# A change to a kernel

A Trainium2 kernel in raw Bass. Each change is traced through the code before it is run; then its result is given, and at the end why.

## The inputs

From the reference program:

~~~python
D_MODEL = 1024
BATCH = 1
SEQ = 512
DEPTH = 1
PLE_DIM = 256
D_MIX = D_MODEL
W_GRP = D_MIX // 4
N_HEADS_GRP = 4
HEAD_DIM = W_GRP // N_HEADS_GRP
GMLP_CHUNK = 128
RGLRU_CONV = 4
RGLRU_C = 8.0
HGRN_CHUNK = 64
POOL_WINDOWS = (2, 4, 8, 16)
D_FF = 2816
FFN_CONV = 3
EPS = 1e-6
COLS_A = 2 * W_GRP
COLS_B = 2 * W_GRP
COLS_C = 4 * W_GRP
COLS_D = W_GRP
OFF_B = COLS_A
OFF_C = OFF_B + COLS_B
OFF_D = OFF_C + COLS_C
D_PROJ = OFF_D + COLS_D
DEPTH_2 = 2
HEAD_DIM_2 = 64
ATTN_Q_HEADS = 8
ATTN_KV_HEADS = 2
ATTN_GROUP = ATTN_Q_HEADS // ATTN_KV_HEADS
ATTN_WIDTH = ATTN_Q_HEADS * HEAD_DIM_2
ATTN_KV_WIDTH = ATTN_KV_HEADS * HEAD_DIM_2
WINDOW = 128
ATTN_BLOCK = 128
RWKV_HEADS = 8
RWKV_WIDTH = RWKV_HEADS * HEAD_DIM_2
DECAY_LORA = 64
ICLR_LORA = 64
GATE_LORA = 128
RWKV_SIZES = (RWKV_WIDTH, RWKV_WIDTH, RWKV_WIDTH, DECAY_LORA, ICLR_LORA, GATE_LORA)
RWKV_COLS = sum(RWKV_SIZES)
RWKV_LN_EPS = 64e-5
RET_HEADS = 8
RET_WIDTH = RET_HEADS * HEAD_DIM_2
RET_CHUNK = 128
def setup_inputs(seed=0):
    out = dict(first_inputs(seed))
    for name, value in second_inputs(seed + 1).items():
        if name != "x":
            out[name + "_2"] = value
    return out
def setup_inputs(seed=0):
    import zlib
    import numpy as np
    out = dict(_drawn_inputs(seed))
    spreads = {}
    factors = {'a_ln_g': 8.0,
     'a_ln_b': 7.787,
     'b_ba': 8.0,
     'b_bx': 8.0,
     'c_norm_g': 5.286,
     'norm2_g': 2.71,
     'norm3_g': 26.327,
     'attn_q_norm_g_2': 8.0,
     'attn_k_norm_g_2': 8.0,
     'attn_sinks_2': 147.906,
     'rwkv_w2_2': 8.0,
     'rwkv_a0_2': 3.614,
     'rwkv_k_k_2': 7.183,
     'rwkv_k_a_2': 5.912,
     'rwkv_lnx_g_2': 6.065,
     'rwkv_lnx_b_2': 5.984,
     'norm2_g_2': 2.706}
    for name, (base, spread) in spreads.items():
        noise = np.random.default_rng([zlib.crc32(name.encode()), seed]).standard_normal(out[name].shape)
        drawn = base * np.exp(spread * noise) if base else spread * noise
        out[name] = jnp.asarray(drawn.astype(out[name].dtype))
    for name, factor in factors.items():
        out[name] = (out[name] * factor).astype(out[name].dtype)
    return out
~~~

## The kernel

This version passes the check below. Parts that the changes do not touch are left out, as marked.

~~~python
from contextlib import ExitStack
import numpy as np
import concourse.bass as bass
from concourse import mybir
F32, F32R, U32 = mybir.dt.float32, mybir.dt.float32r, mybir.dt.uint32
ACT, ALU = mybir.ActivationFunctionType, mybir.AluOpType
AX = mybir.AxisListType
P = 128
T = 512
NT = T // P
D = 1024
DC = D // P
LAYERS = 2
HD = 64
CH = 64
FFC = 2816 // P
# ... lines 17 to 20 left out
LINE, START = 512, 128
# ... lines 22 to 27 left out
V_MU, V_W0, V_A0, V_KK, V_KA, V_RK, V_LNG, V_LNB, V_GQ, V_GK, V_SINK = 0, 14, 18, 22, 26, 30, 34, 38, 42, 43, 44
# ... lines 29 to 31 left out
def shape_constants():
# ... lines 33 to 39 left out
    half = HD // 2
# ... lines 41 to 52 left out
    row, col = (i % CH)[:, None], np.arange(CH)[None, :]
# ... lines 54 to 57 left out
    lev = [(i[:, None] // (2 * m) == i[None, :] // (2 * m)) & (i[:, None] % (2 * m) < m) & (i[None, :] % (2 * m) >= m)
           for m in (1, 2, 4, 8, 16, 32, 64)]
# ... lines 60 to 79 left out
def build(nc, dram, out):
    ctx = ExitStack()
    with ctx:
        at = [16512]
# ... lines 84 to 100 left out
        K = {}
# ... lines 102 to 119 left out
        at[0] = base
# ... lines 121 to 123 left out
        at[0] = base
        for name, shape in RETAT:
            K[name], _ = place(name, shape)
        at[0] = max(end, at[0])
        z_rw, rw_at = place("z_rw", (14, T), line=START)
# ... lines 129 to 143 left out
        rw = {}
        for name, shape in (("kk", (T,)), ("sq", (T,)), ("kp", (T,)), ("a", (T,)), ("Lr", (T,)), ("Dl", (T,)), ("eM", (T,)),
                            ("bon", (T,)), ("AR", (NT, 3, P)), ("tokV", (NT, P)), ("tokK", (NT, P)), ("AW", (NT, 2, 2, HD)),
                            ("SCB", (2, NT, 3, CH)), ("SCK", (2, NT, 2, CH)), ("G", (2, NT, CH)),
                            ("T", (NT, 2, P)), ("TL", (2, 2, NT, CH)), ("AU", (2, NT, 2, HD)), ("pc", (2, NT, 2)), ("stay", (14,)), ("end", (8,)), ("centre", (P,))):
            if name in ("kk", "bon", "TL"):
                over, size = {"kk": ("X", (2, NT, CH)), "bon": ("Y", (2, NT, CH)), "TL": ("S", (2 * NT, HD))}[name]
# ... lines 151 to 153 left out
        at[0] = scratch
# ... lines 155 to 163 left out
        at[0] = mixer
        rt = {}
        for name, shape in (("t1", (4, P)), ("t2", (4, P)), ("qr", (4, P)), ("kr", (4, P)), ("qx", (4, P)),
                            ("kz", (T,)), ("vt", (T,)), ("R", (4, P)), ("ST", (2, 4, P)), ("sq", (4, P)),
# ... lines 168 to 170 left out
        at[0] = mixer
# ... lines 172 to 175 left out
        at[0] = max(end_rt, at[0])
        an["k"], _ = place("an_k", (2, P + T))
        assert at[0] <= 229376, at[0]
        at[0] = mixer
# ... lines 180 to 182 left out
        an["sq"], _ = place("an_sq", (T,))
        an["ones"], _ = place("an_ones", (P,), F32R)
# ... lines 185 to 190 stand in the diff
        w_split = [sem(f"w_split{s}") for s in range(2)]
        w_half = [sem(f"w_half{s}") for s in range(2)]
# ... lines 193 to 204 left out
        s1 = {n: sem("b1_" + n) for n in (
            "z", "vT", "iev", "act1", "vn", "wm", "sv", "conv", "ri", "sig", "la", "ea", "mlt", "scan", "hx", "rh", "hl", "qs", "lv",
            "ex", "qk", "sc", "scev", "sca", "free", "ed", "edx", "kh", "qe", "khT", "khv", "o", "kv", "st", "on", "os", "osq", "pool", "dwy", "sqr",
            "gel", "sil")}
        s2 = {n: sem("rw_" + n) for n in (
            "z", "lora_in", "wa", "sig", "kks", "L", "exp", "nrm_in", "nrm", "rn", "root", "pk", "ops", "tr", "tok",
            "sc", "scev", "g1", "tl", "y", "yi", "g", "xt", "gev", "w", "wev", "au", "auev", "tq", "tev", "qev", "dd", "y0", "st",
            "yo", "gd", "ysq", "yvar", "yroot", "gate", "done")}
        s3 = {n: sem("rt_" + n) for n in (
            "z", "sw", "vT", "rot", "sc", "kz", "vt", "o", "osb", "osum", "root", "silu", "done")}
        s4 = {n: sem("an_" + n) for n in (
            "sq", "ss", "root", "kn", "kc", "sc", "mx", "p", "pn", "pT", "pTe", "o", "done")}
# ... lines 217 to 223 left out
        def mid(ap, n):
            return ap.unsqueeze(1).to_broadcast([ap.shape[0], n, ap.shape[1]])
        def r3(ap, k):
            return ap.rearrange("p (a b) -> p a b", a=k)
# ... lines 228 to 292 left out
        def _(pool):
# ... lines 294 to 356 left out
            top, low, both = slice(0, HD), slice(HD, P), slice(0, P)
# ... lines 358 to 390 left out
            with pool.Fori(0, LAYERS) as l:
# ... lines 392 to 400 left out
                    nc.gpsimd.tensor_tensor(rw["TL"][:, lev % 2].rearrange("p h n t -> p (h n) t"), tl,
                                            K["lev"][:, lev:lev + 1, :].to_broadcast([P, 8, CH]), ALU.mult)
                    pool.drain()
                    pool.sem_inc(s2["tl"], 1)
                def next_operands(j):
# ... lines 406 to 409 left out
                    nc.gpsimd.tensor_tensor(rw["bon"][:], rw["kp"][:], rw["Dl"][:], ALU.mult)
                    pool.drain()
                    nc.gpsimd.tensor_tensor(rw["kp"][:], rw["kp"][:], rw["eM"][:], ALU.mult)
                    pool.wait_ge(s2["exp"], l * 8 + 2 * j + 2)
                    pool.sem_inc(pool_turn, 1)
                    R = rw["AR"][:, :, 1 + j % 2, :]
# ... lines 416 to 452 left out
        def _(pe):
# ... lines 454 to 458 left out
            def mm(o, a, b, first, last, shared=False):
                return nc.tensor.matmul(o, a, b, start=first, stop=last, skip_group_check=shared)
# ... lines 461 to 617 left out
            for lev in range(8):
                pe.wait_ge(s1["qk"], lev + 1)
                for half in range(2):
# ... lines 621 to 634 left out
                    last.then_inc(s1["sc"], 1)
                    count += 1
                if lev == 0:
                    pe.wait_ge(s1["z"], 7)
                    pe.wait_ge(s1["sig"], 1)
# ... lines 640 to 648 left out
                            last = nc.tensor.transpose(o, z[:, 8 + j, n * P:(n + 1) * P], K["ident"][:])
# ... lines 650 to 664 left out
            for j in range(2):
                for n in range(1, NT):
                    sl = slice(n * P, (n + 1) * P)
# ... lines 668 to 744 left out
            for l in range(LAYERS):
                I = B1_PAIRS + l * LAYER_PAIRS
                def after(name, j, k, per):
                    pe.wait_ge(s2[name], l * 4 * per + j * per + k)
                    pe.sem_inc(pe_turn, 1)
# ... lines 750 to 765 left out
                both = [(0, 0), (1, 1), (0, 1), (1, 0)]
                corners = [(0, 0), (0, 1), (1, 0), (1, 1)]
                half = [slice(0, HD), slice(HD, P)]
                def chunk(n, c):
                    return slice(n * P + c * CH, n * P + (c + 1) * CH)
                def col(n):
                    return slice(n * CH, (n + 1) * CH)
                def other(p, c):
# ... lines 774 to 780 stand in the diff
                    to, frm, at = bank[k // 2], rw[("sq", "bon")[k // 2]], slice(k % 2 * 2 * P, (k % 2 + 1) * 2 * P)
                    last = head_sums(to[:, at], frm[:, at])
                    if k % 2:
                        last.then_inc(s2["nrm"], 1)
# ... lines 785 to 793 stand in the diff
                    R = 1 + j % 2
                    fills = iter(FILLS[min(j, 1)])
                    passes = 0
                    def fill():
                        nonlocal passes
                        k = next(fills)
                        while k:
                            s, lo = passes // 24, passes % 24
                            n = min(k, 24 - lo)
# ... lines 803 to 852 stand in the diff
                            after("wev", j, 1, 1)
                            lora(j + 1)
                        elif lev == 4 and j > 0:
                            if j < 3:
                                after("sig", j + 1, 1, 1)
# ... lines 858 to 862 left out
                        for n in range(NT):
                            for p, c in corners:
                                h = other(p, c)
                                last = mm(bank[3 + p][half[c], col(n)], Y[h, p, n, :], G[h, p, n, :], True, True)
                        last.then_inc(s2["g"], 2)
                        fill()
# ... lines 869 to 872 left out
                    for n in range(NT):
                        for p, c in corners:
                            h = other(p, c)
                            last = mm(bank[p][half[c], n * P:(n + 1) * P], G[h, p, n, :],
                                      AW[h, n, p].rearrange("p a b -> p (a b)"), True, True)
                    last.then_inc(s2["au"], 1)
                    fill()
                    after("auev", j, 2, 2)
                    for n in range(NT):
                        for p, c in both:
                            last = mm(bank[c][half[p], n * P:(n + 1) * P], AU[half[c], p, n, 0, :],
                                      SCB[half[c], p, n, 1:3, :].rearrange("p a b -> p (a b)"), True, True)
# ... lines 885 to 902 stand in the diff
                    after("qev", j, 1, 1)
                    after("y0", j, 1, 1)
                    if j < 3:
                        sums(j + 1, 0)
                        sums(j + 1, 1)
                    for i in range(1, 2 * NT):
# ... lines 909 to 925 stand in the diff
                    late(0, I, xg, full, xg_ready, DC * (2 * l + 3), early=True)
                    stats(2 * l + 5)
# ... lines 928 to 954 left out
                def key_sums():
# ... lines 956 to 960 left out
                    for n in range(NT):
                        last = nc.tensor.transpose(bank[5][:, n * P:(n + 1) * P], z_at[:, 5, n * P:(n + 1) * P], K["ident"][:])
# ... lines 963 to 981 left out
                def after(sems, name, n, k=1, per=1):
                    pe.wait_ge(sems[name], (l * NT + n) * per + k)
                    pe.sem_inc(pe_turn, 1)
                def values(n):
# ... lines 986 to 988 left out
                    for j in range(4):
                        last = nc.tensor.transpose(bank[5][:, j * P:(j + 1) * P], z_rt[:, 12 + j, n * P:(n + 1) * P], K["ident"][:])
                    last.then_inc(s3["vT"], 1)
                def attend(n):
                    after(s4, "kc", n)
                    for j in range(4):
                        for p in range(2):
                            r = slice(p * HD, (p + 1) * HD)
# ... lines 997 to 999 left out
                    last.then_inc(s4["sc"], 1)
                for n in range(NT):
# ... lines 1002 to 1010 left out
                    for j in range(4):
                        for p in range(2):
                            r = slice(p * HD, (p + 1) * HD)
# ... lines 1014 to 1016 left out
                    if n < NT - 1:
                        for j in range(4):
                            last = nc.tensor.transpose(bank[4][:, j * P:(j + 1) * P], rt["kr"][:, j, :], K["ident"][:])
                    last.then_inc(s3["sc"], 1)
# ... lines 1021 to 1024 left out
                    if n > 0:
                        for j in range(4):
                            js = slice(j * P, (j + 1) * P)
                            mm(to[:, js], rt["R"][:, j, :], rt["qx"][:, j, :], j == 0, False, True)
# ... lines 1029 to 1087 left out
        def _(dve):
# ... lines 1089 to 1091 left out
            def tt(o, a, b, op=ALU.mult):
                return v.tensor_tensor(o, a, b, op)
# ... lines 1094 to 1205 left out
            tt(K["ws"][:], K["ws"][:], mid(K["causal"][:], 4)).then_inc(s1["wm"], 1)
# ... lines 1207 to 1215 left out
            def col(k):
                return vec[:, k:k + 1]
# ... lines 1218 to 1236 left out
            dve.wait_ge(s1["sig"], 1)
# ... lines 1238 to 1266 left out
            def chosen(lev):
                for half in range(2):
                    dve.wait_ge(s1["sc"], 2 * lev + half + 1)
# ... lines 1270 to 1471 left out
            with dve.Fori(0, LAYERS) as l:
# ... lines 1473 to 1478 left out
                v.scalar_tensor_tensor(rw["centre"][:], K["headones"][:], -1.0 / HD, K["ident"][:], ALU.mult, ALU.add)
                def shifted(i, s, j):
                    h, zj = bank[2 + s], z_rw[:, j, :]
# ... lines 1482 to 1487 left out
                def after(name, j, k, per):
                    dve.wait_ge(s2[name], l * 4 * per + j * per + k)
# ... lines 1490 to 1492 left out
                def in_chunks(ap):
                    return ap.rearrange("p (i t) -> p i t", t=CH)
                kk, sq, kp, ra, Lr, Dl, eM, bon = (rw[k][:] for k in ("kk", "sq", "kp", "a", "Lr", "Dl", "eM", "bon"))
                A_ = rw["AR"][:, :, 0, :]
                def decays(j, step):
                    zr, zk = z_rw[:, j, :], z_rw[:, 4 + j, :]
                    if step == 1:
                        after("sig", j, 1, 1)
# ... lines 1501 to 1503 left out
                    elif step == 2:
                        tt(eM, Lr, eM, ALU.subtract)
                        v.tensor_scalar(rw["end"][:], in_chunks(Lr)[:, :, CH - 1], -DECAY, None, ALU.mult)
                        say("L")
                    elif step == 4:
                        after("sig", j, 1, 1)
                        dve.sem_inc(dve_turn, 1)
                        v.tensor_scalar(kp, ra, -1.0, pcol(V_KA + j, 1), ALU.add, ALU.mult)
                        dve.drain()
                    elif step == 5:
                        v.scalar_tensor_tensor(kp, kp, 1.0, zk, ALU.add, ALU.mult)
                        dve.drain()
                    elif step == 6:
                        v.scalar_tensor_tensor(bon, zr, pcol(V_RK + j, 1), kp, ALU.mult, ALU.mult)
                        say("nrm_in")
                def normal(j):
                    zk = z_rw[:, 4 + j, :]
                    after("yroot", j, 1, 1)
                    dve.sem_inc(dve_turn, 1)
                    v.scalar_tensor_tensor(zk, zk, pcol(V_LNG + j, 1), bank[0][:], ALU.mult, ALU.mult)
                    dve.drain()
                    v.scalar_tensor_tensor(zk, zk, pcol(V_LNB + j, 1), z_rw[:, j, :], ALU.add, ALU.add)
                    dve.drain()
# ... lines 1527 to 1533 stand in the diff
                    dve.drain()
                def low(j):
                    tt(y1_lo[:, j, :], z_rw[:, 4 + j, :], bits(y1_hi[:, j, :]), ALU.subtract)
# ... lines 1537 to 1542 left out
                def first_operands():
                    R = rw["AR"][:, :, 1, :]
                    after("exp", 0, 2, 2)
                    after("nrm", 0, 2, 2)
                    tt(bon, kp, Dl)
                    tt(R, r3(z_rw[:, 0, :], NT), R)
                    dve.drain()
                    tt(kp, kp, eM)
# ... lines 1551 to 1554 left out
                def negated(j):
                    v.scalar_tensor_tensor(A_, r3(bank[0][:], NT), -1.0, A_, ALU.mult, ALU.mult)
# ... lines 1557 to 1559 left out
                def operands(j):
                    if j > 0:
                        dve.wait_ge(s2["pk"], l * 3 + j)
                    tt(Dl, bank[0][:], Dl)
                    tt(eM, bank[0][:], eM)
                    say("ops")
                def bonus(j):
                    after("nrm", j, 2, 2)
                    tt(z_rw[:, j, :], bank[1][:], z_rw[:, 8 + j, :])
                    say("ops")
                def rwkv_pair(j):
                    F = I + 2 * j
# ... lines 1572 to 1578 stand in the diff
                        tt(rw["SCB"][:, p, :, 0:2, :].rearrange("p n s t -> p n (s t)"), r3(bank[3 + p][:], NT), mid(K["rwmask"][:], NT))
                        say("scev")
                    raw = [r3(bank[3 + p][:], NT)[:, :, 0:CH] for p in range(2)]
                    for p in range(2):
                        tt(raw[p], raw[p], mid(K["lev"][:, 0, :], NT))
                    dve.drain()
                    first = [rw["G"][:, 0].rearrange("p n t -> p (n t)"), rw["AU"][:].rearrange("p h n s t -> p (h n s t)")[:, 0:NT * CH]]
                    for p in range(2):
                        tt(r3(first[p], NT), raw[p], mid(K["ident64"][:], NT), ALU.add)
                    dve.drain()
# ... lines 1589 to 1603 stand in the diff
                        elif lev == 4 and j < 3:
                            decays(j + 1, 1)
                        elif lev == 5:
# ... lines 1607 to 1610 left out
                        if lev < 5:
                            after("g", j, 2 * lev, 10)
                            dve.sem_inc(dve_turn, 1)
# ... lines 1614 to 1622 stand in the diff
                    after("au", j, 1, 1)
                    v.tensor_copy(rw["AU"][:, 1].rearrange("p n s t -> p (n s t)"), bank[1][:])
                    say("auev")
                    if j < 3:
# ... lines 1627 to 1633 stand in the diff
                        rc = rw["AR"][:, :, 1 + j % 2, c * CH:(c + 1) * CH]
                        tt(rc, rc, r3(bank[c][:], NT)[:, :, 0:HD], ALU.add)
                    say("qev")
                    for i in range(1, 2 * NT - 1):
                        n, c = i // 2, i % 2
# ... lines 1639 to 1645 stand in the diff
                        elif j < 3 and i != 3:
                            {1: norms, 4: keys_hat, 5: negated, 6: rated}[i](j + 1)
# ... lines 1648 to 1680 left out
                def turned_queries(n):
                    ns = slice(n * P, (n + 1) * P)
                    cosn, sinn = mid(K["cos"][:, ns], 4), mid(K["sin"][:, ns], 4)
# ... lines 1684 to 1689 left out
                def rotated_keys(n):
                    ns = slice(n * P, (n + 1) * P)
                    tt(rt["t1"][:], tile_of(z_rt, 4, 4, n), mid(K["cos"][:, ns], 4))
                    tt(rt["t2"][:], turned[:, 4:8, :], mid(K["sin"][:, ns], 4))
# ... lines 1694 to 1732 left out
                def gate(i, first):
# ... lines 1734 to 1742 left out
                ms(rt["R"][:])
                dve.drain()
                dve.sem_inc(s3["z"], 1)
                def after(sems, name, n, k=1, per=1):
                    dve.wait_ge(sems[name], (l * NT + n) * per + k)
# ... lines 1748 to 1854 left out
        def _(act):
            def fn(o, i, f, **kw):
                return nc.scalar.activation(o, i, f, **kw)
# ... lines 1858 to 1921 left out
            last.then_inc(s1["sig"], 1)
# ... lines 1923 to 1929 left out
            fn(m1["tf"][:], m1["tf"][:], ACT.Ln, bias=1.0).then_inc(s1["sil"], 1)
# ... lines 1931 to 1969 left out
            for b in range(2):
                last = fn(z[:, 16 + b, :], bank[4 + b][:], ACT.Copy)
# ... lines 1972 to 1975 left out
            for j in range(2):
                last = fn(sml[:, 56 + 4 * j:60 + 4 * j], r3(m1["td"][:, j, 0:T], NT)[:, :, P - 1], ACT.Exp)
# ... lines 1978 to 1980 left out
            for lev, at in ((5, 8), (6, 24)):
# ... lines 1982 to 1985 left out
                for j in range(2):
                    fn(low[j], mids[j], ACT.Copy, scale=-1.0)
# ... lines 1988 to 1990 left out
                for j in range(2):
                    for b in range(k):
                        t0 = 2 * m * b
                        fn(e[:, j, t0:t0 + m], m1["td"][:, j, t0:t0 + m], ACT.Exp, scale=-1.0, bias=m1["td"][:, j, t0 + m - 1:t0 + m])
                        last = fn(e[:, j, t0 + m:t0 + 2 * m], m1["td"][:, j, t0 + m:t0 + 2 * m], ACT.Exp, bias=low[j][:, b:b + 1])
                last.then_inc(s1["hl"], 1)
            def corners_of(lev):
                m = 1 << lev
                for half in range(2):
                    act.wait_ge(s1["sc"], 2 * lev + half + 1)
                    for p in range(2):
                        for r in range(0, P, 2 * m):
                            last = fn(att[r:r + m, half, p, :, r + m:r + 2 * m], r3(bank[2 * half + p][r:r + m, :], 4)[:, :, r + m:r + 2 * m], ACT.Copy)
# ... lines 2004 to 2007 left out
            for n in range(NT - 1):
                last = fn(states(n), bank[4 + n // 2][:, (n % 2) * 2 * P:(n % 2 + 1) * 2 * P], ACT.Copy)
# ... lines 2010 to 2019 left out
            for j in range(2):
                act.wait_ge(s1["on"], j + 1)
                fn(m1["ta"][:, j, :], bank[j][:], ACT.Ln, scale=1.0 / HD, bias=K["eps"][:, 0:1])
# ... lines 2023 to 2040 left out
            for j in range(PE_PAIRS):
# ... lines 2042 to 2046 left out
                fn(ffn["act"][:], ffn["t"][:], ACT.Sigmoid).then_inc(h_act, 1)
# ... lines 2048 to 2059 left out
            with act.Fori(0, LAYERS) as l:
# ... lines 2061 to 2064 left out
                fn(z_rw[0:HD, 12, :], z_rw[0:HD, 12, :], ACT.Tanh)
                fn(z_rw[:, 13, :], z_rw[:, 13, :], ACT.Sigmoid).then_inc(s2["lora_in"], 1)
                vec2 = K["vec2"]
                def after(name, j, k, per):
                    act.wait_ge(s2[name], l * 4 * per + j * per + k)
                    act.sem_inc(act_turn, 1)
                def vcol(k):
                    return vec2[:, k:k + 1]
# ... lines 2073 to 2079 stand in the diff
                def exponentials(j):
                    after("L", j, 2, 2)
                    fn(rw["AR"][:, :, 0, :], r3(rw["eM"][:], NT), ACT.Exp, scale=-DECAY)
                    act.drain()
                    fn(rw["eM"][:], rw["Lr"][:], ACT.Exp, scale=DECAY)
                def to_end(j):
                    for i in range(8):
                        at = slice(i * CH, (i + 1) * CH)
                        last = fn(rw["Dl"][:, at], rw["Lr"][:, at], ACT.Exp, scale=DECAY, bias=rw["end"][:, i:i + 1])
                    last.then_inc(s2["exp"], 1)
                def swapped(p, src):
                    G = rw["G"][:, p].rearrange("p n t -> p (n t)")
                    if p == 0:
                        last = fn(G, src, ACT.Copy)
                    else:
                        for c in range(2):
                            last = fn(G[(1 - c) * HD:(2 - c) * HD, :], src[c * HD:(c + 1) * HD, :], ACT.Copy)
                    last.then_inc(s2["gev"], 1)
                def read_out(j):
# ... lines 2099 to 2105 stand in the diff
                    fn(rw["AR"][:, :, 1 + j % 2, :], r3(rw["Lr"][:], NT), ACT.Exp, scale=-DECAY).then_inc(s2["exp"], 1)
                def key_root(j):
                    after("rn", j, 1, 1)
                    rsqrt(bank[0][:], bank[0][:], 1).then_inc(s2["root"], 1)
                def turn(n):
                    for g in range(4):
                        to, frm = slice(g * HD // 2, (g + 1) * HD // 2), slice((g ^ 1) * HD // 2, ((g ^ 1) + 1) * HD // 2)
                        last = fn(turned[to, :, :], tile_of(z_rt, 0, 8, n)[frm, :, :], ACT.Copy)
                    last.then_inc(s3["sw"], 1)
                def squared_out(j):
                    fn(rw["sq"][:], z_rw[:, 4 + j, :], ACT.Square).then_inc(s2["ysq"], 1)
# ... lines 2117 to 2119 left out
                def rwkv_pair(j):
                    if j > 0:
                        read_out(j - 1)
                    else:
# ... lines 2124 to 2138 stand in the diff
                        squared_out(j - 1)
# ... lines 2140 to 2146 stand in the diff
                                after("xt", j, 2 * (lev - 1) + p + 1, 8)
                            else:
                                after("g", j, 2 * (lev - 1) + p + 1, 10)
                            swapped(p, bank[3 + p][:, 0:T // 2])
# ... lines 2151 to 2157 stand in the diff
                        elif lev == 4 and j > 0:
                            spread(j - 1)
                    after("au", j, 1, 1)
                    fn(rw["AU"][:, 0].rearrange("p n s t -> p (n s t)"), bank[0][:], ACT.Copy).then_inc(s2["auev"], 1)
# ... lines 2162 to 2164 left out
                    for c in range(2):
                        for p in range(2):
                            rows = slice(p * HD, (p + 1) * HD)
                            last = fn(rw["T"][rows, :, c, rows], r3(bank[c][rows, :], NT)[:, :, HD:P], ACT.Copy)
# ... lines 2169 to 2188 left out
                def gate_sigmoid(i):
                    act.wait_ge(o_gate, l * O_PAIRS + i + 1)
                    act.sem_inc(act_turn, 1)
                    fn(ffn["act"][:], ffn["t"][:], ACT.Sigmoid).then_inc(o_sig, 1)
                def root_of(count, pairs):
                    act.wait_ge(s4["ss"], AT_PAIRS * l + count)
                    act.sem_inc(act_turn, 1)
                    for o, b in pairs:
                        fn(o, bank[b][:], ACT.Ln, scale=1.0 / HD, bias=K["eps"][:, 0:1])
# ... lines 2198 to 2204 left out
                def query_squares(i):
# ... lines 2206 to 2209 left out
                    for c in (2 * i, 2 * i + 1):
                        last = fn(an["hi"][:, c, :], bank[c][:], ACT.Copy)
# ... lines 2212 to 2221 left out
                fn(z_at[:, 5, :], bank[5][:], ACT.Copy).then_inc(s4["root"], 1)
# ... lines 2223 to 2225 left out
                def after(sems, name, n, k=1, per=1):
                    act.wait_ge(sems[name], (l * NT + n) * per + k)
                    act.sem_inc(act_turn, 1)
                for n in range(NT):
                    after(s3, "vT", n)
                    fn(rt["vt"][:], bank[5][:], ACT.Copy).then_inc(s3["vt"], 1)
# ... lines 2232 to 2241 left out
                    fn(rt["sq"][:], r3(read_bank(n)[:], 4), ACT.Square).then_inc(s3["osb"], 1)
                    after(s3, "osum", n)
                    rsqrt(rt["sq"][:], r3(bank[4][:], 4), HD, 0).then_inc(s3["root"], 1)
                    table(SIGMOID)
                    after(s4, "kn", n)
                    for kv in range(2):
                        r, q, at_n = slice(kv * HD, (kv + 1) * HD), slice((1 - kv) * HD, (2 - kv) * HD), slice(n * P + P, n * P + 2 * P)
                        last = fn(an["k"][q, kv, at_n], an["k"][r, kv, at_n], ACT.Copy)
# ... lines 2250 to 2304 left out
def lay_out(a):
# ... lines 2306 to 2317 left out
    both = [c for j in range(FFC) for c in (j, FFC + j)]
    def ffn(name, up, down):
        pairs, at = slots(up, both), 0
# ... lines 2321 to 2340 left out
    for l in range(LAYERS):
# ... lines 2342 to 2352 left out
        gate, up = slots(w["w_ffn_gate"]).reshape(FFC, P, DC * P), slots(w["w_ffn_up"]).reshape(FFC, P, DC * P)
        pairs, at = np.stack([gate, up], 1), 0
# ... lines 2355 to 2381 left out
~~~

## The check

Each version is built for the chip and then run in the instruction-level simulator with its race detector on. The run must end, and the outputs must be finite and agree with the reference within bounds. A version can fail by a data race, a semaphore race, a deadlock, NaN or inf, wrong values, a read of memory that it has not written, or a refusal by the build. The simulator fills memory that was never written with NaN and refuses most reads of bytes that still belong to an earlier tile.

## Change 1, to the kernel above

~~~diff
--- before.py
+++ after.py
@@ -185,6 +185,7 @@
         assert at[0] <= end_rt, at[0]
         acc = [ctx.enter_context(nc.psum_tensor(f"acc{s}", [P, T], F32)) for s in range(2)]
         bank = [ctx.enter_context(nc.psum_tensor(f"bank{s}", [P, T], F32)) for s in range(6)]
+        XB = YB = (2, 5)
         def sem(name):
             return ctx.enter_context(nc.semaphore(name))
         raw_in = [sem(f"raw_in{s}") for s in range(2)]
@@ -774,7 +775,7 @@
                     return half[c if p == 0 else 1 - c]
                 def lora(j):
                     mm(bank[0][:], K["w2"][0:HD, j, :], z_rw[0:HD, 12, :], True, True)
-                    mm(bank[5][:], K["a2"][HD:P, j, :], z_rw[HD:P, 12, :], True, True).then_inc(s2["wa"], 1)
+                    mm(bank[1][:], K["a2"][HD:P, j, :], z_rw[HD:P, 12, :], True, True).then_inc(s2["wa"], 1)
                 def sums(j, k):
                     if k % 2 == 0:
                         after(("kks", "nrm_in")[k // 2], j, 1, 1)
@@ -785,9 +786,16 @@
                 def variance(j):
                     after("ysq", j, 2, 2)
                     head_sums(bank[0][:], rw["sq"][:]).then_inc(s2["yvar"], 1)
-                    mm(bank[5][:], K["g2"][:, j, :], z_rw[:, 13, :], True, True).then_inc(s2["gate"], 1)
-                FILLS = ((22, 4, 4, 5, 5, 4, 5, 3, 5, 4, 5, 5, 3, 4, 2, 2, 2, 3, 3, 3, 3),
-                         (7, 3, 4, 6, 6, 5, 6, 4, 6, 1, 6, 7, 7, 5, 3, 2, 2, 4, 4, 4, 4))
+                    mm(bank[5 if j == 3 else 1][:], K["g2"][:, j, :], z_rw[:, 13, :], True, True).then_inc(s2["gate"], 1)
+                FILLS = ((23, 9, 1, 5, 3, 5, 3, 5, 4, 5, 6, 4, 4, 2, 2, 2, 3, 4, 3, 3),
+                         (4, 10, 3, 6, 5, 6, 4, 6, 1, 6, 7, 8, 5, 3, 2, 3, 4, 5, 4, 4))
+                def state_products(j):
+                    R = 1 + j % 2
+                    for i in range(1, 2 * NT):
+                        n, c = i // 2, i % 2
+                        for p in range(2):
+                            last = mm(bank[YB[c]][half[p], col(n)], rw["S"][half[p], i, :], rw["AR"][half[p], n, R, half[c]], False, True, True)
+                    last.then_inc(s2["yo"], 1)
                 def rwkv_pair(j):
                     F = I + 2 * j
                     G, X, Y, AU, AW, SCB, SCK = (rw[k] for k in ("G", "X", "Y", "AU", "AW", "SCB", "SCK"))
@@ -803,50 +811,52 @@
                             part(s % 2, F + s // 2, lo, lo + n)
                             passes, k = passes + n, k - n
                     fill()
+                    if j > 0:
+                        state_products(j - 1)
                     after("ops", j, 1, 2)
-                    if j > 0:
-                        after("ysq", j - 1, 1, 2)
                     for n in range(NT):
                         for p, c in both:
                             last = mm(bank[3 + p][half[c], n * P:(n + 1) * P], rw["eM"][half[p], chunk(n, c)],
                                       rw["AR"][half[p], n, 0:R + 1:R, half[c]], True, True)
                     last.then_inc(s2["sc"], 1)
+                    after("ops", j, 2, 2)
                     for n in range(NT):
-                        mm(bank[0][:, n * P:(n + 1) * P], z_rw[:, 8 + j, n * P:(n + 1) * P], rw["centre"][:], True, True)
+                        for p, c in both:
+                            last = mm(bank[1 - p][half[c], n * P:(n + 1) * P], rw["kp"][half[p], chunk(n, c)],
+                                      rw["AR"][half[p], n, 0:R + 1:R, half[c]], True, True)
+                    last.then_inc(s2["sc"], 1)
+                    if j > 0:
+                        after("ysq", j - 1, 1, 2)
+                    for n in range(NT):
+                        mm(bank[2][:, n * P:(n + 1) * P], z_rw[:, 8 + j, n * P:(n + 1) * P], rw["centre"][:], True, True)
                     for n in range(NT):
                         last = nc.tensor.transpose(bank[5][:, n * P:(n + 1) * P], rw["bon"][:, n * P:(n + 1) * P], K["ident"][:])
                     last.then_inc(s2["tr"], 1)
                     fill()
-                    after("ops", j, 2, 2)
-                    for n in range(NT):
-                        nc.tensor.transpose(bank[1][:, n * P:(n + 1) * P], rw["Dl"][:, n * P:(n + 1) * P], K["ident"][:])
-                    for n in range(NT):
-                        last = nc.tensor.transpose(bank[2][:, n * P:(n + 1) * P], rw["AR"][:, n, 0, :], K["ident"][:])
-                    last.then_inc(s2["tr"], 1)
-                    after("tok", j, 1, 2)
-                    for n in range(NT):
-                        for p, c in both:
-                            last = mm(bank[(5, 0)[p]][half[c], n * P:(n + 1) * P], rw["kp"][half[p], chunk(n, c)],
-                                      rw["AR"][half[p], n, 0:R + 1:R, half[c]], True, True)
-                    last.then_inc(s2["sc"], 1)
-                    fill()
                     for lev in range(1, 6):
                         after("tl", j, lev, 6)
                         if lev == 1:
-                            after("tok", j, 2, 2)
+                            after("tok", j, 1, 2)
                             after("g1", j, 1, 1)
                         else:
                             after("xt", j, 2 * (lev - 1), 8)
                         for n in range(NT):
                             for p, c in corners:
-                                last = mm(bank[1 + p][other(p, c), col(n)], rw["TL"][half[c], lev % 2, p, n, :], X[half[c], p, n, :], True, True)
+                                last = mm(bank[XB[p]][other(p, c), col(n)], rw["TL"][half[c], lev % 2, p, n, :], X[half[c], p, n, :], True, True)
                         last.then_inc(s2["y"], 2)
                         fill()
-                        if lev == 2:
+                        if lev == 1:
                             after("scev", j, 4, 4)
                             for n in range(NT):
+                                nc.tensor.transpose(bank[0][:, n * P:(n + 1) * P], rw["Dl"][:, n * P:(n + 1) * P], K["ident"][:])
+                            for n in range(NT):
+                                last = nc.tensor.transpose(bank[1][:, n * P:(n + 1) * P], rw["AR"][:, n, 0, :], K["ident"][:])
+                            last.then_inc(s2["tr"], 1)
+                        elif lev == 2:
+                            after("tok", j, 2, 2)
+                            for n in range(NT):
                                 for p, c in corners:
-                                    last = mm(bank[(5, 0)[p]][other(p, c), col(n)],
+                                    last = mm(bank[1 - p][other(p, c), col(n)],
                                               SCK[half[c], p, n, 0, :], rw["tokV"][half[c], n, half[p]], True, True)
                             last.then_inc(s2["w"], 1)
                         elif lev == 3 and j < 3:
@@ -885,18 +895,18 @@
                     last.then_inc(s2["tq"], 1)
                     for n in range(NT):
                         for p, c in both:
-                            mm(bank[2 + c][half[p], col(n)], SCB[half[c], p, n, 2, :], AU[half[c], p, n, 1, :], n == 0, False, True)
+                            mm(bank[3 + c][half[p], col(n)], SCB[half[c], p, n, 2, :], AU[half[c], p, n, 1, :], n == 0, False, True)
                     for n in range(NT):
                         for p, c in both:
-                            last = mm(bank[2 + c][half[p], col(n)], rw["tokK"][half[c], n, half[p]], rw["tokV"][half[c], n, half[p]],
+                            last = mm(bank[3 + c][half[p], col(n)], rw["tokK"][half[c], n, half[p]], rw["tokV"][half[c], n, half[p]],
                                       False, True, True)
                     last.then_inc(s2["dd"], 1)
                     for n in range(NT):
                         for p, c in both:
-                            mm(bank[4 + c][half[p], col(n)], AU[half[c], p, n, 1, :], SCB[half[c], p, n, 1, :], n == 0, False, True)
+                            mm(bank[YB[c]][half[p], col(n)], AU[half[c], p, n, 1, :], SCB[half[c], p, n, 1, :], n == 0, False, True)
                     for n in range(NT):
                         for p, c in both:
-                            last = mm(bank[4 + c][half[p], col(n)], rw["tokV"][half[c], n, half[p]], SCK[half[c], p, n, 1, :],
+                            last = mm(bank[YB[c]][half[p], col(n)], rw["tokV"][half[c], n, half[p]], SCK[half[c], p, n, 1, :],
                                       False, False, True)
                     last.then_inc(s2["y0"], 1)
                     fill()
@@ -909,17 +919,14 @@
                         n, c = i // 2, i % 2
                         after("st", j, i, 7)
                         if i < 2 * NT - 1:
-                            mm(bank[2 + c][:, col(n)], rw["T"][:, n, c, :], rw["S"][:, i, :], False, True, True).then_inc(s2["dd"], 1)
+                            mm(bank[3 + c][:, col(n)], rw["T"][:, n, c, :], rw["S"][:, i, :], False, True, True).then_inc(s2["dd"], 1)
                         if j < 3 and i < 3:
                             sums(j + 1, i + 1)
                         if i < 2 * NT - 1:
                             fill()
                     assert passes == 96
-                    for i in range(1, 2 * NT):
-                        n, c = i // 2, i % 2
-                        for p in range(2):
-                            last = mm(bank[4 + c][half[p], col(n)], rw["S"][half[p], i, :], rw["AR"][half[p], n, R, half[c]], False, True, True)
-                    last.then_inc(s2["yo"], 1)
+                    if j == 3:
+                        state_products(j)
                 if l == 0:
                     first_slots(I)
                 else:
@@ -1527,7 +1534,7 @@
                 def gated(j):
                     zk = z_rw[:, 4 + j, :]
                     after("gate", j, 1, 1)
-                    tt(zk, zk, bank[5][:])
+                    tt(zk, zk, bank[5 if j == 3 else 1][:])
                     say("gd")
                 def high(j):
                     v.tensor_copy(y1_hi[:, j, :], z_rw[:, 4 + j, :])
@@ -1572,7 +1579,7 @@
                     def take(s, k):
                         scaled(s, F + k, z_rt[:, 4 * j + 2 * k + s, :]).then_inc(acc_free[s], 1)
                     def key_scores(p):
-                        tt(rw["SCK"][:, p].rearrange("p n s t -> p n (s t)"), r3(bank[(5, 0)[p]][:], NT), mid(K["rwmask"][:], NT))
+                        tt(rw["SCK"][:, p].rearrange("p n s t -> p n (s t)"), r3(bank[1 - p][:], NT), mid(K["rwmask"][:], NT))
                         say("scev")
                     after("sc", j, 1, 2)
                     for p in range(2):
@@ -1589,15 +1596,15 @@
                     for p in range(2):
                         v.transpose(rw["X"][:, p].rearrange("p n t -> p (n t)"), first[p])
                     say("g1")
+                    after("sc", j, 2, 2)
+                    for p in range(2):
+                        key_scores(p)
                     for lev in range(1, 6):
                         after("y", j, 2 * lev, 10)
                         for p in range(2):
-                            tt(rw["Y"][:, p], r3(bank[1 + p][:, 0:T // 2], NT), mid(K["ident64"][:], NT), ALU.add)
+                            tt(rw["Y"][:, p], r3(bank[XB[p]][:, 0:T // 2], NT), mid(K["ident64"][:], NT), ALU.add)
                         say("yi", 2)
-                        if lev == 1:
-                            after("sc", j, 2, 2)
-                            key_scores(0)
-                        elif lev == 2:
+                        if lev == 2:
                             take(0, 0)
                         elif lev == 3 and j > 1:
                             low(j - 2)
@@ -1614,9 +1621,7 @@
                             for p in range(2):
                                 v.transpose(rw["X"][:, p].rearrange("p n t -> p (n t)"), bank[3 + p][:, 0:T // 2])
                             say("xt", 2)
-                        if lev == 1:
-                            key_scores(1)
-                        elif lev == 2 and j > 1:
+                        if lev == 2 and j > 1:
                             high(j - 2)
                         elif lev == 4 and j < 3:
                             decays(j + 1, 4)
@@ -1627,7 +1632,7 @@
                         for step in (2, 5, 6):
                             decays(j + 1, step)
                     after("dd", j, 1, 7)
-                    v.tensor_copy(rw["S"][:, 1, :], bank[2][:, 0:HD])
+                    v.tensor_copy(rw["S"][:, 1, :], bank[3][:, 0:HD])
                     say("st")
                     after("tev", j, 1, 1)
                     for c in range(2):
@@ -1639,7 +1644,7 @@
                         after("dd", j, i + 1, 7)
                         dve.sem_inc(dve_turn, 1)
                         v.scalar_tensor_tensor(rw["S"][:, i + 1, :], rw["S"][:, i, :], rw["pc"][:, j % 2, n, c:c + 1],
-                                               bank[2 + c][:, n * HD:(n + 1) * HD], ALU.mult, ALU.add)
+                                               bank[3 + c][:, n * HD:(n + 1) * HD], ALU.mult, ALU.add)
                         say("st")
                         if i == 2:
                             take(0, 1)
@@ -2073,7 +2078,7 @@
                 def sigmoids(j):
                     after("wa", j, 1, 1)
                     fn(rw["eM"][:], bank[0][:], ACT.Sigmoid, bias=vcol(V_W0 + j))
-                    fn(rw["a"][:], bank[5][:], ACT.Sigmoid, bias=vcol(V_A0 + j)).then_inc(s2["sig"], 1)
+                    fn(rw["a"][:], bank[1][:], ACT.Sigmoid, bias=vcol(V_A0 + j)).then_inc(s2["sig"], 1)
                 def keys(j):
                     fn(rw["kk"][:], z_rw[:, 4 + j, :], ACT.Identity, scale=vcol(V_KK + j))
                     fn(rw["sq"][:], z_rw[:, 4 + j, :], ACT.Square, scale=vcol(V_KK + j)).then_inc(s2["kks"], 1)
@@ -2099,7 +2104,7 @@
                     after("yo", j, 1, 1)
                     y = z_rw[:, 4 + j, :].rearrange("p (n c t) -> p n c t", n=NT, c=2)
                     for c in range(2):
-                        last = fn(y[:, :, c, :], r3(bank[4 + c][:, 0:T // 2], NT), ACT.Copy)
+                        last = fn(y[:, :, c, :], r3(bank[YB[c]][:, 0:T // 2], NT), ACT.Copy)
                     last.then_inc(s2["ysq"], 1)
                 def receptance(j):
                     fn(rw["pc"][:, j % 2], rw["Lr"][:].rearrange("p (n c t) -> p n c t", n=NT, c=2)[:, :, :, CH - 1], ACT.Exp, scale=-DECAY)
@@ -2124,15 +2129,8 @@
                         receptance(0)
                         key_root(0)
                     after("tr", j, 1, 2)
-                    fn(rw["tokV"][:].rearrange("p n e -> p (n e)"), bank[0][:], ACT.Copy)
+                    fn(rw["tokV"][:].rearrange("p n e -> p (n e)"), bank[2][:], ACT.Copy)
                     fn(rw["tokK"][:].rearrange("p n e -> p (n e)"), bank[5][:], ACT.Copy).then_inc(s2["tok"], 1)
-                    after("tr", j, 2, 2)
-                    fn(rw["AW"][:, :, 0, 0, :], r3(bank[2][:], NT)[:, :, 0:HD], ACT.Copy)
-                    for c in range(2):
-                        fn(rw["AW"][(1 - c) * HD:(2 - c) * HD, :, 1, 0, :], r3(bank[2][c * HD:(c + 1) * HD, :], NT)[:, :, HD:P], ACT.Copy)
-                    for p in range(2):
-                        last = fn(rw["SCB"][:, p, :, 2, :], r3(bank[1][:], NT)[:, :, p * HD:(p + 1) * HD], ACT.Copy)
-                    last.then_inc(s2["tok"], 1)
                     after("g1", j, 1, 1)
                     swapped(1, rw["AU"][:].rearrange("p h n s t -> p (h n s t)")[:, 0:NT * CH])
                     if j > 0:
@@ -2140,7 +2138,15 @@
                     if j < 3:
                         table(SIGMOID)
                     for lev in range(1, 6):
-                        if lev == 3 and j < 3:
+                        if lev == 1:
+                            after("tr", j, 2, 2)
+                            fn(rw["AW"][:, :, 0, 0, :], r3(bank[1][:], NT)[:, :, 0:HD], ACT.Copy)
+                            for c in range(2):
+                                fn(rw["AW"][(1 - c) * HD:(2 - c) * HD, :, 1, 0, :], r3(bank[1][c * HD:(c + 1) * HD, :], NT)[:, :, HD:P], ACT.Copy)
+                            for p in range(2):
+                                last = fn(rw["SCB"][:, p, :, 2, :], r3(bank[0][:], NT)[:, :, p * HD:(p + 1) * HD], ACT.Copy)
+                            last.then_inc(s2["tok"], 1)
+                        elif lev == 3 and j < 3:
                             sigmoids(j + 1)
                         for p in range(2):
                             if lev < 5:
@@ -2151,7 +2157,7 @@
                         if lev == 2:
                             after("w", j, 1, 1)
                             for p in range(2):
-                                last = fn(rw["AW"][:, :, p, 1, :], r3(bank[(5, 0)[p]][:, 0:T // 2], NT), ACT.Copy)
+                                last = fn(rw["AW"][:, :, p, 1, :], r3(bank[1 - p][:, 0:T // 2], NT), ACT.Copy)
                             last.then_inc(s2["wev"], 1)
                         elif lev == 3 and j < 3:
                             table(LOG_EXP)
~~~

### Trace

1. Hunks in order.
- `XB = YB = (2, 5)`: names a bank pair.
- `lora`: second product goes from bank 5 to bank 1.
- `variance`: gate product goes to bank 1, or to bank 5 for j=3. `FILLS` is rewritten. `state_products` is added.
- PE `rwkv_pair`: `state_products(j-1)` follows the first fill. Key scores move up to banks 1 and 0. `centre` goes to bank 2. The `Dl` and `AR` transposes move to lev 1, banks 0 and 1. y goes to `XB`, w to `bank[1 - p]`. One fill is dropped.
- PE tail: dd moves to banks 3/4, y0 to banks 2/5, and state products run at the end only for j=3.
- DVE: `gated`, `key_scores` (both before lev 1), Y and S reads follow the banks.
- ACT: `sigmoids`, `read_out`, tokV and W follow. The AW/SCB copies move into lev 1.

2. Fill counts. The old pair has 3 fills before the levels, 10 in them, 2 after `au` and `y0`, and 6 in the state loop, so 21. The new one has 20, and both new rows have 20 entries. Row 0 runs 23, 32, 33, 38, 41, 46, 49, 54, 58, 63, 69, 73, 77, 79, 81, 83, 86, 90, 93, 96. Row 1 runs 4, 14, 17, 23, 28, 34, 38, 44, 45, 51, 58, 66, 71, 74, 76, 79, 83, 88, 92, 96. `assert passes == 96` holds and no `next` runs out.

3. Can a fill deadlock against `take`? `take(0, 0)` sits in DVE lev 2 after `yi` and needs pass 24. For j≥1 that pass falls in the fill straight after y of lev 2 (23 to 28), before PE waits on anything later from DVE. `take(0, 1)` at i=2 needs pass 72, and the y0 fill reaches 74 (79 for j=0). The calls for slot 1 are left out. Pass 48 moves from the lev 4 y fill to the lev 4 g fill, before the waits of lev 5. Nothing printed closes a cycle.

4. Bank names on both sides. Key scores: PE `bank[1 - p]`, DVE `r3(bank[1 - p][:], NT)`. W: PE and ACT `bank[1 - p]`. `Dl` goes to bank 0 and SCB is copied from bank 0; `AR` goes to bank 1 and AW from bank 1. `centre` goes to bank 2, tokV from bank 2; `bon` to 5, tokK from 5. dd: 3+c on both sides, with `S[1]` from bank 3. y0, state products and `read_out`: `YB[c]`. Gate and `gated` share one expression in j. All agree.

5. Do y0 sums survive until the delayed products? After y0 of j, PE writes banks 3/4 (dd), banks 0/1 (`sums`, k//2) and acc. The next pair's first fill writes acc. Then `state_products(j)` adds with start False. y0 started each quadrant at n=0 only, and no start touches banks 2/5 in between, so the Trainium skill's PSUM rule gives accumulation onto set bits. The overwrite by `centre` waits `after("ysq", j - 1, 1, 2)`, which `read_out` raises after both banks are copied.

6. Are the SBUF operands of the delayed products still intact? They use `S[1..7]` and `AR` slot 1+(j-1)%2. `after("st", j, i, 7)` at i=7 ran before the previous pair ended, so `S[7]` exists. The layout table pairs `TL` with `S`, so the Pool's next TL could land on S. TL is a product involving this pair's scores, which DVE writes only after `after("sc", j, 1, 2)`. PE raises sc after `state_products(j-1)`, and the skill's tensor page says matmuls complete in program order. AR alternates by j. The slot is reused by `receptance(j+1)`, on ACT after `read_out(j-1)`, which waited yo. Both hold.

7. Does sc's first product into banks 3/4, now without the ysq wait, race? Those banks last held dd, read by DVE up to st 7, which PE awaited. y is no longer in bank 4. Key scores into 1/0 follow `after("ops", j, 2, 2)`: `operands` read bank 0 and `bonus` bank 1, one ops each. `kp` is settled by pk (or `first_operands`) before ops. For j=0 the same wait covers the earlier `shifted` reads of bank 2.

8. Lev 1 by hand, j=1. PE waits tl 7, tok 3 and g1 2, so banks 2 and 5 are copied out before y. `bon` shares space with Y, which DVE writes only after y, later on PE than the `bon` transpose. PE then waits scev 8: two SCB and two SCK signals, the latter now before DVE's lev loop and needing only sc 2, already issued. Transposes follow into 0/1, tr reaches 4, ACT copies, and tok reaches 4. PE lev 2 awaits tok 4 before w. ACT waits tr before it waits g of lev 1, the order PE issues them. There is no cycle. `Dl` and `AR[...0]` are next written by ACT after its own tr wait.

9. Bank 1 later. lora(j+1) waits wev, so W has been copied. `variance(j-1)` waits sig(j+1) for j<3. For j=3 the guard lies in left-out lines, and W and `variance` already met in bank 0 and bank 5 there. `sums(j+1, 2)` follows qev. For `lora(0)`, `nrm_in` follows DVE's sig wait before bank 1 is reused.

10. Does `au` overwrite bank 1 while `gated(j-1)` reads it? The gate formerly sat in bank 5, first reused by y0. The lines before `au` are left out. `normal(j-1)` reads bank 0, which `au` also writes, and `normal` raises no semaphore. The first signal printed after it is `say("gd")` in `gated`. A wait that protects bank 0 thus most plausibly waits gd and covers bank 1. The exact line is unseen.

11. Tail, j=3. dd into 3/4 follows lev 5's G copies, since au reads G. y0 into 2/5 follows the lev 5 yi that g awaited. After the loop `state_products(3)` runs, and the bank 5 gate waits ysq 2, past the read-out. Engines and operands are legal: each DVE op has one PSUM input, and the key-score products of one bank share one row half.

12. Weighing. Counts, banks and overlays agree. The riskiest new access is `au` over the gate in bank 1, closed by inference from bank 0 and gd. The delayed products are closed by the ysq wait and PE order. The forecast is a pass, with a PSUM race as the remaining risk.

Verdict before the run: it passes the check (chance of passing: 85 in 100).

### Result

The version passed the check. It also gave the right result on a Trainium2 chip.

## Why change 1 passed

A near version failed with a data race:

~~~text
PsumBankConflict: PSUM bank conflict (core 0): PE WRITE(bank3) and the earlier PE WRITE(bank3) both use PSUM bank 5, partitions 0-31, and nothing orders them: the earlier instruction is PE instruction #3336 and engine PE is only synchronized with PE instructions through #3315. PSUM collision: two Tensor Engine matmuls from different row tiles (stationary operands at SBUF partitions 0 and 64, tiling mode 64x64) write the same PSUM bank quadrant (partitions 0-63 and 0-63) without ordering. The PE array runs different row tiles of one tiling mode concurrently; on trn2 this is NRT error 1004 (PSUM_COLLISION) at 4 or more fp32 columns per matmul and silently wrong sums at 1-2 columns.
[cut]
~~~

From that version to this one (the hunks that bear on the fault; 14 others are left out):

~~~diff
--- before.py
+++ after.py
@@ -186,4 +186,5 @@
         acc = [ctx.enter_context(nc.psum_tensor(f"acc{s}", [P, T], F32)) for s in range(2)]
         bank = [ctx.enter_context(nc.psum_tensor(f"bank{s}", [P, T], F32)) for s in range(6)]
+        XB = YB = (2, 5)
         def sem(name):
             return ctx.enter_context(nc.semaphore(name))
@@ -771,11 +772,9 @@
                 def col(n):
                     return slice(n * CH, (n + 1) * CH)
-                def two(c, n):
-                    return slice((c * NT + n) * CH, (c * NT + n + 1) * CH)
                 def other(p, c):
                     return half[c if p == 0 else 1 - c]
                 def lora(j):
                     mm(bank[0][:], K["w2"][0:HD, j, :], z_rw[0:HD, 12, :], True, True)
-                    mm(bank[5][:], K["a2"][HD:P, j, :], z_rw[HD:P, 12, :], True, True).then_inc(s2["wa"], 1)
+                    mm(bank[1][:], K["a2"][HD:P, j, :], z_rw[HD:P, 12, :], True, True).then_inc(s2["wa"], 1)
                 def sums(j, k):
                     if k % 2 == 0:
@@ -897,16 +896,16 @@
                     for n in range(NT):
                         for p, c in both:
-                            mm(bank[3][half[p], two(c, n)], SCB[half[c], p, n, 2, :], AU[half[c], p, n, 1, :], n == c == 0, False, True)
+                            mm(bank[3 + c][half[p], col(n)], SCB[half[c], p, n, 2, :], AU[half[c], p, n, 1, :], n == 0, False, True)
                     for n in range(NT):
                         for p, c in both:
-                            last = mm(bank[3][half[p], two(c, n)], rw["tokK"][half[c], n, half[p]], rw["tokV"][half[c], n, half[p]],
+                            last = mm(bank[3 + c][half[p], col(n)], rw["tokK"][half[c], n, half[p]], rw["tokV"][half[c], n, half[p]],
                                       False, True, True)
                     last.then_inc(s2["dd"], 1)
                     for n in range(NT):
                         for p, c in both:
-                            mm(bank[2][half[p], two(c, n)], AU[half[c], p, n, 1, :], SCB[half[c], p, n, 1, :], n == c == 0, False, True)
+                            mm(bank[YB[c]][half[p], col(n)], AU[half[c], p, n, 1, :], SCB[half[c], p, n, 1, :], n == 0, False, True)
                     for n in range(NT):
                         for p, c in both:
-                            last = mm(bank[2][half[p], two(c, n)], rw["tokV"][half[c], n, half[p]], SCK[half[c], p, n, 1, :],
+                            last = mm(bank[YB[c]][half[p], col(n)], rw["tokV"][half[c], n, half[p]], SCK[half[c], p, n, 1, :],
                                       False, False, True)
                     last.then_inc(s2["y0"], 1)
@@ -921,5 +920,5 @@
                         after("st", j, i, 7)
                         if i < 2 * NT - 1:
-                            mm(bank[3][:, two(c, n)], rw["T"][:, n, c, :], rw["S"][:, i, :], False, True, True).then_inc(s2["dd"], 1)
+                            mm(bank[3 + c][:, col(n)], rw["T"][:, n, c, :], rw["S"][:, i, :], False, True, True).then_inc(s2["dd"], 1)
                         if j < 3 and i < 3:
                             sums(j + 1, i + 1)
@@ -1646,5 +1645,5 @@
                         dve.sem_inc(dve_turn, 1)
                         v.scalar_tensor_tensor(rw["S"][:, i + 1, :], rw["S"][:, i, :], rw["pc"][:, j % 2, n, c:c + 1],
-                                               bank[3][:, (c * NT + n) * HD:(c * NT + n + 1) * HD], ALU.mult, ALU.add)
+                                               bank[3 + c][:, n * HD:(n + 1) * HD], ALU.mult, ALU.add)
                         say("st")
                         if i == 2:
~~~

The place that could most easily have broken is the `dd` group. Its stationary operands are `SCB[half[c], ...]` and `tokK[half[c], ...]`, so c=0 uses row tile 0 and c=1 row tile 64, while p picks the output half. `both` contains (0, 0) and (0, 1), so both row tiles write partitions 0-63. `mm(bank[3 + c][half[p], col(n)], ...)` keeps them in different banks.

The near version had `bank[3][half[p], two(c, n)]`: both c in one bank, in different columns. The message reports that: two writes to `bank3`, row tiles 0 and 64, partitions 0-63, unordered. It names no source line; the pair is likely p=0, c=0 against p=0, c=1 in `dd`. The near `y0` on `bank[2]` has the same shape; `YB[c]` separates it here.

The rule stands in the message and the Trainium skill's PSUM page: different row tiles must not write one bank and quadrant at once, and disjoint columns do not help. The kernel before the change was protected alike by `bank[2 + c]` and `bank[4 + c]`. Between `y0` and the delayed products, which choose the row tile by p, PE's `after("y0", j, 1, 1)` gives order.

The trace in hindsight. No step decided it: step 4 matches `3 + c` for writer and reader but never asks about row tiles. Step 11 asks only for the key scores.

Step 3, "Pass 48 moves from the lev 4 y fill to the lev 4 g fill", is false for j=0: there it moves from the lev 2 g fill (44 to 49) to the lev 3 y fill (46 to 49).

Step 8, "needing only sc 2": at j=1 `after("sc", j, 2, 2)` waits for 4 in the first layer. The same step's "before it waits g of lev 1" is false as well: below lev 5 ACT waits `after("xt", ...)`, which DVE raises after its own wait on g, so the order still holds.

Step 10 guessed the wait before `au`. Its "`normal` raises no semaphore" overlooks `dve.sem_inc(dve_turn, 1)`, which stands before the read of bank 0 and so cannot guard that read. Steps 6, 7 and 9 also lean on left-out lines (where `receptance` is called, `pk`, the j=3 guard). The pass settles these doubts for the simulator; the correct chip result agrees but does not prove the absence of a race.

To carry over. When a change packs matmul outputs into fewer PSUM banks, list for each bank and quadrant the start partition of every stationary operand: 64-row products of one tiling mode from row tiles 0 and 64 need different banks, different quadrants, or a wait or an explicit drain that orders them, and disjoint columns are not enough.
